# A change to a kernel

A Trainium2 kernel in Tile. Each change is traced through the code before it is run; then its result is given, and at the end why.

## The inputs

From the reference program:

~~~python
D_MODEL = 1024
BATCH = 1
SEQ = 512
DEPTH = 2
DEC_BATCH = 1
DEC_SEQ = 256
PAST_LEN = 128
GRID_W = 64
HEAD_DIM = 64
D_FF = 2752
NORM_EPS = 1e-6
ROPE_THETA = 10000.0
Q_BLOCK = 128
NA_HEADS = 8
NA_WIN_ROWS = 8
NA_WIN_COLS = 16
MLA_HEADS = 8
MLA_Q_RANK = 384
MLA_KV_RANK = 256
MLA_NOPE_DIM = 64
MLA_ROPE_DIM = 32
MLA_V_DIM = 64
GQA_HEADS = 16
GQA_KV_HEADS = 4
N_EVEN = (DEPTH + 1) // 2
N_ODD = DEPTH // 2
NA_WIDTH = NA_HEADS * HEAD_DIM
AB_IN_WIDTH = 3 * NA_WIDTH + MLA_Q_RANK + MLA_KV_RANK + MLA_ROPE_DIM
AB_OUT_WIDTH = NA_WIDTH + MLA_HEADS * MLA_V_DIM
C_OUT_WIDTH = GQA_HEADS * HEAD_DIM
C_IN_WIDTH = C_OUT_WIDTH + 2 * GQA_KV_HEADS * HEAD_DIM
kernel_name = "hybrid_grid_encoder_na_mla_gqa"
_drawn_inputs = setup_inputs
def setup_inputs(seed: int = 0) -> dict:
    key = jax.random.key(seed)
    ks = jax.random.split(key, 24)
    def dense(k, shape, fan_in):
        return jax.random.normal(k, shape, jnp.float32) * (fan_in ** -0.5)
    def gain(k, shape):
        return 1.0 + 0.02 * jax.random.normal(k, shape, jnp.float32)
    return {
        "x_prompt": jax.random.normal(ks[0], (BATCH, SEQ, D_MODEL), jnp.float32),
        "x_sample": jax.random.normal(ks[1], (DEC_BATCH, DEC_SEQ, D_MODEL), jnp.float32),
        "norm_ffn1": gain(ks[2], (DEPTH, D_MODEL)),
        "ffn1_wg": dense(ks[3], (DEPTH, D_MODEL, D_FF), D_MODEL),
        "ffn1_wu": dense(ks[4], (DEPTH, D_MODEL, D_FF), D_MODEL),
        "ffn1_wd": dense(ks[5], (DEPTH, D_FF, D_MODEL), D_FF),
        "norm_mix": gain(ks[6], (DEPTH, D_MODEL)),
        "ab_w_in": dense(ks[7], (N_EVEN, D_MODEL, AB_IN_WIDTH), D_MODEL),
        "ab_na_bias": 0.02 * jax.random.normal(ks[8], (N_EVEN, NA_HEADS, 2 * NA_WIN_ROWS - 1, 2 * NA_WIN_COLS - 1), jnp.float32),
        "ab_q_norm": gain(ks[9], (N_EVEN, MLA_Q_RANK)),
        "ab_w_uq": dense(ks[10], (N_EVEN, MLA_Q_RANK, MLA_HEADS * (MLA_NOPE_DIM + MLA_ROPE_DIM)), MLA_Q_RANK),
        "ab_kv_norm": gain(ks[11], (N_EVEN, MLA_KV_RANK)),
        "ab_w_ukv": dense(ks[12], (N_EVEN, MLA_KV_RANK, MLA_HEADS * (MLA_NOPE_DIM + MLA_V_DIM)), MLA_KV_RANK),
        "ab_w_out": dense(ks[13], (N_EVEN, AB_OUT_WIDTH, D_MODEL), AB_OUT_WIDTH),
        "c_w_in": dense(ks[14], (N_ODD, D_MODEL, C_IN_WIDTH), D_MODEL),
        "c_q_norm": gain(ks[15], (N_ODD, HEAD_DIM)),
        "c_k_norm": gain(ks[16], (N_ODD, HEAD_DIM)),
        "c_w_out": dense(ks[17], (N_ODD, C_OUT_WIDTH, D_MODEL), C_OUT_WIDTH),
        "norm_ffn2": gain(ks[18], (DEPTH, D_MODEL)),
        "ffn2_wg": dense(ks[19], (DEPTH, D_MODEL, D_FF), D_MODEL),
        "ffn2_wu": dense(ks[20], (DEPTH, D_MODEL, D_FF), D_MODEL),
        "ffn2_wd": dense(ks[21], (DEPTH, D_FF, D_MODEL), D_FF),
        "final_norm": gain(ks[22], (D_MODEL,)),
    }
def setup_inputs(seed=0):
    import zlib
    import numpy as np
    out = dict(_drawn_inputs(seed))
    spreads = {}
    factors = {'norm_ffn1': 4.479,
     'norm_mix': 8.0,
     'ab_na_bias': 8.0,
     'ab_q_norm': 8.0,
     'ab_kv_norm': 8.0,
     'c_q_norm': 8.0,
     'c_k_norm': 8.0,
     'norm_ffn2': 5.111,
     'final_norm': 2.825}
    for name, (base, spread) in spreads.items():
        noise = np.random.default_rng([zlib.crc32(name.encode()), seed]).standard_normal(out[name].shape)
        drawn = base * np.exp(spread * noise) if base else spread * noise
        out[name] = __import__('jax').numpy.asarray(drawn.astype(out[name].dtype))
    for name, factor in factors.items():
        out[name] = (out[name] * factor).astype(out[name].dtype)
    return out
~~~

## The kernel

This version passes the check below. Parts that the changes do not touch are left out, as marked.

~~~python
from collections import deque
from contextlib import ExitStack
import numpy as np
import concourse.bass as bass
import concourse.tile as tile
from concourse import mybir
from concourse.masks import make_identity
F32 = mybir.dt.float32
F32R = mybir.dt.float32r
AF = mybir.ActivationFunctionType
ALU = mybir.AluOpType
AX = mybir.AxisListType
E = mybir.EngineType
NOSYNC = mybir.DependencyInfo(mybir.DependencyClass.NoSync, mybir.DependencyReason.DATA)
P = 128
D = 1024
KT = D // P
DFF = 2752
NP_, NS = 512, 256
T = NP_ + NS
TT = T // P
PR, SR, GW = NP_ // 64, NS // 64, 64
EPS = 1e-6
HD = 64
NAH, MH, GH, GKV = 8, 8, 16, 4
# ... lines 26 to 28 left out
TH = T // 2
HALVES = (slice(0, TH), slice(TH, T))
# ... lines 31 to 45 left out
class Weights:
    def __init__(self, k, pool, tag, bufs):
        self.k, self.pool, self.tag, self.bufs = k, pool, tag, bufs
        self.todo, self.raw, self.ready = deque(), deque(), []
# ... lines 50 to 52 left out
    def entry(self, load, prepare):
        self.todo.append((load, prepare))
    def fetch(self, n):
        while len(self.raw) < n and len(self.raw) < len(self.todo):
            self.raw.append(self.todo[len(self.raw)][0]())
    def push(self, i, phases=9):
        while self.todo and len(self.ready) <= i:
            self.fetch(1)
            self.ready.append([0, self.todo.popleft()[1](self.raw.popleft()), None])
        if len(self.ready) <= i:
            return
        r = self.ready[i]
        while r[0] < phases:
            if not hasattr(r[1], "send"):
                r[0], r[2] = 9, r[1]
                break
            try:
                next(r[1])
                r[0] += 1
            except StopIteration as e:
                r[0], r[2] = 9, e.value
# ... lines 74 to 76 left out
    def get(self, ahead=0):
        self.prefetch(1 + ahead)
        return self.ready.pop(0)[2]
class Filler:
    def __init__(self, gen):
        self.gen, self.done, self.credit, self.over = gen, set(), 0.0, False
    def step(self):
# ... lines 84 to 103 left out
class Kernel:
    def __init__(self, tc, ctx, I):
        self.tc, self.nc, self.ctx, self.I = tc, tc.nc, ctx, I
        nc = self.nc
        self.const = ctx.enter_context(tc.tile_pool(name="const", bufs=1))
        self.dram = ctx.enter_context(tc.tile_pool(name="dram", bufs=1, space=bass.MemoryType.DRAM))
# ... lines 110 to 122 left out
        self.wp = ctx.enter_context(tc.tile_pool(name="w", bufs=3))
        self.gu = Weights(self, self.wp, "gu", 4)
        self.side = "right"
        self.anchor = None
        self.hpool = self.xpool = None
    def pool(self, name, bufs=1, side="left", **kw):
        return self.tc.tile_pool(name=name, bufs=bufs, side=side, reuse_waits="tile", **kw)
    def psum_pool(self, name, bufs=1):
        return self.tc.tile_pool(name=name, bufs=bufs, space=bass.MemoryType.PSUM, reuse_waits="tile")
    def other(self):
        return "left" if self.side == "right" else "right"
    def load_weight(self, parts, rows, n):
        raw = self.wp.tile([P, 1024], F32, tag="raw", name="raw")
        for view, src in parts(raw):
# ... lines 137 to 172 left out
        self.xp = p
# ... lines 174 to 179 left out
    def load_x(self, src, psum, stage, gain):
        nc = self.nc
        raws, g = [], None
        for i in range(TT):
# ... lines 184 to 186 left out
            if i == 0:
                g = gain()
            if i in (1, 3):
                self.gu.fetch(i // 2 + 1)
        for i, raw in enumerate(raws):
            c = slice(i * P, (i + 1) * P)
            for half in range(2):
                ps = psum.tile([P, 512], F32, tag="ps", name="ps")
# ... lines 195 to 205 left out
                self.norm_half(0, psum.tile([P, 512], F32, tag="ps", name="ps"), g)
                self.gu.prefetch(2)
        self.rstd(self.ms, 3, TT)
        for q in (1, 0):
            for j in range(KT):
                self.spill(j, q)
        return g
    def raw_stats(self, stage, raw, i):
        if i == 0:
            self.ms = self.const.tile([P, TT], F32, tag="ms", name="ms", bufs=2)
        sq = stage.tile([P, D], F32, name="xsq")
        self.nc.scalar.activation(out=sq, in_=raw, func=AF.Square, accum_out=self.ms[:, i:i + 1])
    def rstd(self, ms, a=0, b=TT, src=None):
        nc = self.nc
        nc.vector.tensor_scalar(out=ms[:, a:b], in0=ms[:, a:b] if src is None else src, scalar1=1.0 / D, scalar2=EPS, op0=ALU.mult, op1=ALU.add)
        nc.gpsimd.tensor_tensor(out=self.rc[:, a:b], in0=ms[:, a:b], in1=self.expo[:, a:b], op=ALU.pow)
    def spread(self, j, gain, q):
        nc = self.nc
        x, h, l = (t[:, j, HALVES[q]] for t in (self.x, self.h, self.l))
        nc.scalar.activation(out=h, in_=x, func=AF.Copy, scale=gain[:, j:j + 1])
        nc.vector.scalar_tensor_tensor(out=l, in0=x, scalar=gain[:, j:j + 1], in1=f32(h), op0=ALU.mult, op1=ALU.subtract)
        self.square(j, q)
    def square(self, j, q):
        nc = self.nc
        c = HALVES[q]
        if j == 0:
            nc.scalar.activation(out=self.ss[:, c], in_=self.x[:, j, c], func=AF.Square)
        else:
            sq = self.xp.tile([P, TH], F32, tag="sq", name="sq", bufs=2)
# ... lines 235 to 241 stand in the diff
    def norm_parts(self, q, ps, gain):
        nc = self.nc
        rr = self.rstd_rows(q, ps)
        x = self.xn[q]
# ... lines 246 to 248 left out
        yield
        for j in range(KT):
            nc.vector.scalar_tensor_tensor(out=x[:, j], in0=self.x[:, j, HALVES[q]], scalar=gain[:, j:j + 1], in1=rr,
                                           op0=ALU.mult, op1=ALU.mult)
            if j % 2:
# ... lines 254 to 256 left out
                pairs.append((hi, lo, x[:, j - 1:j + 1]))
                if len(pairs) > 1:
                    low(*pairs.pop(0))
                    yield
        low(*pairs[0])
    def rstd_cols(self, ps, tiles=range(TT), exact=True):
        nc = self.nc
        a, b = tiles[0], tiles[-1] + 1
        if exact:
            sh = self.xp.tile([P, T], F32R, tag="sq", name="ssh", bufs=2)
            sl = self.xp.tile([P, T], F32R, tag="sq", name="ssl", bufs=2)
# ... lines 268 to 276 left out
        ms = self.const.tile([P, TT], F32, tag="ms", name="ms", bufs=2)
        self.rstd(ms, a, b, ps[:, :2 * TT].rearrange("p (t two) -> p t two", two=2)[:, a:b, 0])
    def rstd_rows(self, q, ps):
        nc = self.nc
        n = TT // 2
# ... lines 282 to 287 left out
        for m, r in enumerate((rh, rl)):
            d = self.xp.tile([P, n, P], F32R, tag="sq", name="diag", bufs=2)
            nc.vector.tensor_tensor(out=d, in0=ident, in1=f32(r).rearrange("p (t o) -> p t o", o=1).broadcast_to([P, n, P]), op=ALU.mult)
            nc.tensor.matmul(ps[:, :TH], self.onesr, d.rearrange("p t c -> p (t c)"), start=m == 0, stop=m == 1)
        return ps[:, :TH]
    def gains(self, name, row):
        g = self.const.tile([P, KT], F32, name=f"g_{name}_{row}")
# ... lines 295 to 297 left out
    NS = 20
    OPS = {1: "b11", 2: "b21", 3: "b22", 4: "t4", 5: "t1", 6: "t2", 7: "t3"}
    def split_high(self, raw, pool=None, tag="gu", bufs=4, n=1024):
# ... lines 301 to 305 left out
    def plan_ffn(self, n, wg, wu, wd):
        nf = DFF // P
        F = self.F[n] = Obj()
        cols = lambda w, t: w.rearrange("(k p) f -> p k f", p=P)[:, :, t * P:(t + 1) * P]
        def both(raw, ws=(wg, wu)):
            r = raw.rearrange("p (k s c) -> p k s c", k=KT, s=2)
            return [(r[:, :, s, :], w.rearrange("(k p) f -> p k f", p=P)[:, :, nf * P:]) for s, w in enumerate(ws)]
        whole = lambda src: lambda raw: [(raw.rearrange("p (k c) -> p k c", k=KT), src)]
# ... lines 314 to 318 left out
        F.tq = [self.dram.tile([7, P, 2, TH], F32, name=f"tq{n}_{q}") for q in range(self.NS // 4)]
        F.rest = [self.dram.tile([P, T], F32, name=f"rest{n}_{q}") for q in range(2)]
        F.wd, F.U = wd, {}
        F.ahead = self.NS // 4 - (n == 0)
        for i in self.DOWN:
            if i == 0:
                self.plan_rest(wd)
                continue
            for q in range(self.NS // 4):
# ... lines 328 to 342 stand in the diff
        c = 4 * q + b - 1
        src = F.wd[:self.NS * P].rearrange("(t p) d -> p t d", p=P)[:, c:c + 3:2, 512 * (a - 1):512 * a]
        self.nc.sync.dma_start(out=tile.rearrange("p (m c) -> p m c", m=2), in_=src)
        return tile
    def plan_down(self, F, i, q):
        tt = self.nc.vector.tensor_tensor
        new = lambda: self.wp.tile([P, 1024], F32, tag="raw", name="raw")
        block = lambda a, b: lambda: self.load_block(new(), F, q, a, b)
# ... lines 351 to 354 left out
        def first():
            F.A[q] = self.load_block(new(), F, q, 1, 1)
            return F.A[q]
        def unit(pick, out=None, a=None, b=None, op=ALU.subtract):
            def gen(raw):
                t = lambda n: raw if n == "raw" else getattr(F, n)[q]
                if out:
                    tt(out=t(out), in0=t(a), in1=t(b), op=op)
                yield
                u = self.split_high(t(pick))
                yield
                self.split_low(t(pick), u)
                return u
            return gen
        self.gu.entry(*{
            1: lambda: (first if q < self.RAW else lambda: stash("A", 1, 1), unit("raw")),
            4: lambda: (lambda: stash("C", 2, 2), unit("C")),
            5: lambda: (block(2, 1), unit("C", "C", "raw", "C", ALU.add)),
            6: lambda: (lambda: None, unit("C", "C", "C", "A")),
            7: lambda: (block(2, 1), unit("raw", "raw", "A", "raw")),
            2: lambda: (block(1, 2), unit("raw", "A", "raw", "C")),
            3: lambda: (lambda: None, unit("A")),
# ... lines 377 to 381 left out
    def mm3h(self, out, wh, wl, xh, xl, start, stop, more=False):
        nc = self.nc
        pairs = [(wh, xh), (wh, xl)] + ([(wl, xh)] if wl is not None else [])
# ... lines 385 to 387 left out
    def ffn(self, n, gain, kind, done, after, final, jobs):
        F = self.F[n]
        other = self.other()
        with ExitStack() as ctx:
            ctx.enter_context(self.tc.manual_schedule(engines={E.PE, E.DVE, E.Activation, E.SP}))
            F.ring = ring = ctx.enter_context(self.pool("ring", side=other))
            F.early = ctx.enter_context(self.pool("early", side=other))
            F.A, F.C = {}, {}
            self.tu = Weights(self, ring, "t", 2)
            self.plan_acts(F, ring)
            with ExitStack() as cb:
                p = cb.enter_context(self.pool("combb", side=other))
                for m in ("b22", "t1", "t2", "t3"):
# ... lines 401 to 421 stand in the diff
            U[t, "a"] = self.split_high(g)
        elif n == 1:
            self.split_low(g, U[t, "a"])
        elif n == 2:
            U[t, "d"] = self.split_high(u[:, H:], F.evac, "gd", 2, H) if t else self.split_high(u[:, H:], n=H)
        elif n == 3:
            self.split_low(u[:, H:], U[t, "d"])
        elif n == 4:
            tt(out=u[:, H:], in0=u[:, :H], in1=u[:, H:], op=ALU.add)
        elif n == 5:
            sub(u[:, :H], g[:, :H], u[:, :H])
        elif n == 6:
            sub(g[:, :H], u[:, H:], g[:, :H])
        elif n == 7:
            sub(g[:, H:], g[:, H:], g[:, :H])
        elif n == 8:
            U[t, "c"] = self.split_high(g)
        elif n == 9:
            self.split_low(g, U[t, "c"])
        elif n == 10:
# ... lines 442 to 448 stand in the diff
        comb = self.comb
        lo, hi = slice(0, KT // 2), slice(KT // 2, KT)
        us = [self.gu.get(2 - i) for i in range(3)]
        H = 512
        tt = nc.vector.tensor_tensor
        U = F.U
        slab = lambda n: F.ring.tile([P, 2, TH], F32, tag="r", name=n, bufs=9)
        def unit(q, i, ks=range(KT), ps=None):
            wh, wl = us[i]
            ps = ps or psum()
            for k in ks:
                w = slice(k * P, (k + 1) * P)
                bh, bl = (t[:, k % 4] for t in comb[f"b{k // 4 + 1}{q + 1}"])
                self.mm3h(ps[:, :TH], wh[:, w], wl[:, w], bh, bl, k == 0, k == KT - 1)
            return ps
        def evict(q, pss, part):
            if part == 0:
                pss.append(slab("rg"))
                nc.scalar.activation(out=pss[3][:, 0], in_=pss[0][:, :TH], func=AF.Silu)
                nc.scalar.activation(out=pss[3][:64, 1], in_=pss[2][:64, :TH], func=AF.Silu)
# ... lines 469 to 475 stand in the diff
                nc.sync.dma_start(out=F.rest[0][:, HALVES[q]], in_=g[:, 0])
            else:
                tt(out=g[:64, 1], in0=g[:64, 1], in1=pss[4][:64], op=ALU.mult)
                nc.sync.dma_start(out=F.rest[1][:64, HALVES[q]], in_=g[:64, 1])
# ... lines 480 to 483 left out
        prep0 = lambda *ns: [self.prep(F, 0, n) for n in ns]
        st = psum()
        ps0 = [unit(0, 0)]
        if self.has_rc:
# ... lines 488 to 499 stand in the diff
        prep0(1)
        high("t1", b(1, 1))
        sub(b(1, 2), b(2, 2), b(1, 2))
        evict(0, ps0, 0)
# ... lines 504 to 510 left out
        evict(0, ps0, 1)
        low("t1", b(1, 1))
        prep0(10)
        def front(n):
            if n == 0:
                prep0(11)
                low("t3", b(1, 2))
                evict(0, ps0, 2)
                evict(1, ps1, 0)
            elif n == 1:
                evict(1, ps1, 1)
                sub(b(2, 1), b(2, 1), b(2, 2))
                comb["t4"] = [cpool.tile([P, KT // 2, TH], F32R, tag=f"bt{q}", name=f"t4{q}") for q in "hl"]
                evict(1, ps1, 2)
                high("t4", b(2, 1))
            elif n == 2:
# ... lines 527 to 532 stand in the diff
            bh, bl = comb[self.OPS[i]]
            for k in range(KT // 2):
                w = slice(o + k * P, o + (k + 1) * P)
                self.mm3h(ps[:, :TH], wh[:, w], wl[:, w], bh[:, k], bl[:, k], first and k == 0, k == KT // 2 - 1, not first)
        def copy(ps, name):
            c = cpool.tile([P, TH], F32, tag=name, name=name, bufs=1)
            nc.scalar.copy(out=c, in_=ps[:, :TH])
            return c
        acts = {}
        def act_up(t, y, g):
            acts[t] = act = slab("act")
            tt(out=act[:, 0], in0=y[:, :TH], in1=g[:, 0], op=ALU.mult)
# ... lines 545 to 564 left out
        def prep(t, *ns):
            for n in ns:
                if t < self.NS:
                    self.prep(F, t, n)
                    if t == self.NS - 1 and n == 0:
                        self.gu.fetch(2)
                elif n == 0:
                    self.gu.fetch(F.ahead)
                    self.tu.fetch(3)
# ... lines 574 to 580 stand in the diff
                if t:
                    act_up(t - 1, *last[:2])
                    act_gate(t - 1, *last[1:][::-1])
                    prep(t, 9, 10)
                g = slab("g")
                product(1, U[t, "a"], 0, y)
                a1 = copy(y, "a1")
                if t:
                    prep(t, 11)
                else:
                    front(0)
                sums(t - 1, 0)
                product(2, U[t, "a"], H, bb)
# ... lines 594 to 630 stand in the diff
            for n in range(4):
                sums(t, n)
    TROW = {1: 0, 2: 1, 3: 2, 5: 3, 6: 4, 7: 5, 4: 6}
    def plan_acts(self, F, ring):
        nc = self.nc
        tu = self.tu
        def load(src, n):
            t = ring.tile([P, T], F32, tag="r", name="traw", bufs=9)
            if n == T:
                nc.sync.dma_start(out=t.rearrange("p (m c) -> p m c", m=2), in_=src)
            elif n > 0:
                nc.sync.dma_start(out=t[:, :n], in_=src)
            else:
                for a in (0, 64):
                    nc.sync.dma_start(out=t[a:a + 64, :-n], in_=src)
            return t
        def split(t, n):
# ... lines 648 to 650 left out
            yield
# ... lines 652 to 654 left out
        for i in self.DOWN + (0,):
            if i == 0:
                c = HALVES[rests]
                rests += 1
                tu.entry(lambda c=c: load(F.rest[0][:, c], TH), lambda t: split(t, TH))
                tu.entry(lambda c=c: load(F.rest[1][:64, c], -TH), lambda t: split(t, TH))
            else:
# ... lines 662 to 673 stand in the diff
            for r, c in {1: [(0, 0)], 4: [(1, 0)], 5: [(1, 1), (0, 1)]}.get(i, []):
                if q < 4:
                    nc.sync.dma_start(out=x[:, 4 * r + q, HALVES[c]], in_=self.xscr[4 * r + q][:, HALVES[c]])
        def add(ps, js, c, w=TH, per=512):
            n = len(js)
            v = ps.rearrange("p (b c) -> p b c", c=per)[:, :n, :w]
            xs = x[:, js[0]:js[0] + n, c]
# ... lines 681 to 694 stand in the diff
                ahead(0)
                reload(i, q)
                if i == 1 and q < self.RAW:
                    a = F.stash.tile([P, 1024], F32, name=f"A{q}")
                    nc.scalar.copy(out=a, in_=F.A[q])
                    F.A[q] = a
                for j in range(4):
                    out = banks[j // 2][:, j % 2 * 512:j % 2 * 512 + TH]
                    for m in range(2):
                        w, c = slice(512 * m + P * j, 512 * m + P * j + P), slice(TH * m, TH * m + TH)
                        self.mm3h(out, wh[:, w], wl[:, w], th[:, c], tl[:, c], first and q + m == 0, q + m == NQ, not first)
                    if j % 2:
                        if q + 1 == NQ:
                            for r, c in self.ADDS[i]:
# ... lines 709 to 718 stand in the diff
                    c = slice(i * P - TH, i * P - TH + P)
                    for j in range(KT):
                        w, o = slice(j * P, (j + 1) * P), ps[:, j * P:(j + 1) * P]
                        self.mm3h(o, wh[:, w], wl[:, w], ah[:, c], al[:, c], True, False)
                        self.mm3h(o, sh[:, w], None, bh[:, c], bl[:, c], False, True)
                    add(ps, range(KT), slice(i * P, (i + 1) * P), P, P)
# ... lines 725 to 738 stand in the diff
                    tu.push(0)
                elif j0 == 4:
                    gu.push(1)
                    gu.push(2, 2)
                if done is not None:
# ... lines 744 to 750 stand in the diff
                continue
# ... lines 752 to 767 stand in the diff
        p = ctx.enter_context(self.pool("fin", side=self.side))
        gb = p.tile([P, D], F32, name="gb")
        nc.sync.dma_start(out=gb, in_=self.I["final_norm"].rearrange("(o d) -> o d", o=1).broadcast_to([P, D]))
        ms = p.tile([P, TT], F32, name="fms")
        def leave(i, ps):
            for j in range(KT):
                nc.tensor.transpose(ps[:, j * P:(j + 1) * P], self.x[:, j, i * P:(i + 1) * P], self.ident)
            y = p.tile([P, D], F32, tag="y", name="y", bufs=3)
            sq = p.tile([P, D], F32, tag="ysq", name="ysq", bufs=2)
            nc.scalar.activation(out=sq, in_=ps, func=AF.Square, accum_out=ms[:, i:i + 1])
# ... lines 778 to 783 left out
    def plan_cols(self, w, segs):
        n = sum(b - a for a, b in segs)
        wv = w.rearrange("(k p) f -> p k f", p=P)
        for half in range(2):
            def parts(raw, half=half):
                r = raw[:, :4 * n].rearrange("p (k c) -> p k c", k=4)
                out, o = [], 0
                for a, b in segs:
                    out.append((r[:, :, o:o + b - a], wv[:, 4 * half:4 * half + 4, a:b]))
                    o += b - a
                return out
            self.gu.plan(parts, P, 4 * n)
    def proj(self, i, us, n, out, k0=0, k1=KT):
        nc = self.nc
        s = slice(i * P, (i + 1) * P)
        for k in range(k0, k1):
# ... lines 800 to 802 left out
            if k == k0 and self.anchor is not None:
                self.tc.add_manual_dep(m.ins, self.anchor.name, NOSYNC, reason="projections between the steps of attention")
            nc.tensor.matmul(out, self.h[:, k, s], wl[:, c], start=False, stop=False)
            nc.tensor.matmul(out, self.l[:, k, s], wh[:, c], start=False, stop=k == KT - 1)
    def tq_bank(self):
        if self.tq_tag is None:
            return self.apsum.tile([P, 512], F32, tag="a", name="tq", bufs=4)
        return self.pj.tile([P, 512], F32, tag=self.tq_tag, name="tq", bufs=1)
    def room(self, need, cap):
        while self.held + need > cap:
            v = self.run_later(-1)
            if isinstance(v, tuple):
                self.fill.done.add(v[1])
# ... lines 816 to 871 left out
    def attention(self, heads, fill, rate, poll, lead=6, pbufs=9, late=False, start_fill=1400):
        nc = self.nc
        pool = self.ap_
        of = pool.tile([P, T], F32, name="of")
        S = [(i, n) for i, h in enumerate(heads) for n in range(h.ns)]
# ... lines 877 to 904 left out
        def s_step():
# ... lines 906 to 919 left out
            src = ps
            if bias is not None:
                for a, b, bt in bias:
                    nc.vector.tensor_tensor(out=pt[:, a:b], in0=ps[:, a:b], in1=bt, op=ALU.add)
                src = pt
# ... lines 925 to 962 left out
        def v_step():
# ... lines 964 to 975 left out
            if n == 0:
                leave(h, outs.pop((i, "s")), [(NP_, 0, NS)])
            if n == h.ns - 1:
                leave(h, outs.pop((i, "p")), [(64, 0, NP_ - 64), (0, NP_ - 64, 64)] if h.rotated else [(0, 0, NP_)])
                poll(h.slot)
            return cost
        def leave(h, o, moves):
# ... lines 983 to 986 left out
            for dst, src, w in moves:
                c, sc = slice(dst, dst + w), slice(src, src + w)
# ... lines 989 to 1010 left out
                c += v_step()
            fill.advance(c * rate)
            poll(None)
# ... lines 1014 to 1030 stand in the diff
            a, m, pad = (0, 31, 0) if o else (7, 16, (w - 31) // 2)
            tv = t[:, o:o + w * rows].rearrange("q (c k) -> q c k", k=rows)
            nc.scalar.copy(out=tv[:, pad + a:pad + a + m], in_=rv[:, a:a + m])
            d = self.dram.tile([rows, NAH, ln, w * rows], F32, name=f"nbd_{name}{w}")
# ... lines 1035 to 1046 stand in the diff
        for m, name in enumerate(("c_q_norm", "c_k_norm")):
            self.after_product(nc.sync.dma_start(out=g[:, m], in_=self.I[name].broadcast_to([P, HD])))
        yield
        nc.vector.tensor_scalar(out=g[:, 0], in0=g[:, 0], scalar1=0.125, scalar2=None, op0=ALU.mult)
        nc.vector.tensor_copy(out=gs[:, :, 0], in_=g)
        nc.vector.tensor_copy(out=gs[:, :, 1, :H2], in_=g[:, :, H2:])
        nc.vector.tensor_copy(out=gs[:, :, 1, H2:], in_=g[:, :, :H2])
        for m, o in enumerate((out, tab)):
            nc.gpsimd.tensor_tensor(out=o, in0=tab, in1=gs[:, m].rearrange("p (o s) d -> p o s d", o=1)
                                    .broadcast_to([P, TT, 2, HD]), op=ALU.mult)
            nc.sync.dma_start(out=self.tabd[:, m], in_=o)
    def after_product(self, op):
        self.tc.add_manual_dep(op.ins, self.last_mm.name, NOSYNC, reason="no haste")
    def load_bias(self, head):
        nc = self.nc
        b = self.bias[head % 2]
        def win(d, rows, width, total, shift, lanes, n):
            base = d[0, head]
            return bass.AP(base.tensor, base.offset + shift * rows,
                           [[(width - 1) * rows, lanes], [NAH * total * width * rows, rows], [1, n]])
        p, pe, s, se = self.nb
        for out, src in ((b[:, 0], win(p, PR, BP, 16, 31 - 8, 16, 256)),
# ... lines 1069 to 1074 left out
            with nc.allow_non_contiguous_dma(reason="windows of the bias table"):
                nc.sync.dma_start(out=out, in_=src)
        return b
    def post_v(self, g):
        def post(pair, v):
            nc = self.nc
            if pair == 0:
                self.nav[g] = self.dram.tile([P, 4, TT, 2 * HD], F32, name=f"nav{g}")
# ... lines 1083 to 1133 left out
    def latent_chunks(self, M):
        nc = self.nc
        for c in range(2):
            us = [self.gu.get() for _ in range(3)]
            for i in range(TT):
# ... lines 1139 to 1158 left out
                done = [(i, ps)]
                if first:
# ... lines 1161 to 1164 left out
                    done = start + done
# ... lines 1166 to 1186 left out
    def split_v(self, hi, lo, i, v):
        nc = self.nc
        src = v.rearrange("p (a d) -> p a d", d=HD)
# ... lines 1190 to 1255 left out
    def out_operand(self, fill, order, bufs, bounce=True):
        nc = self.nc
        self.ot = ExitStack()
        S = Obj()
        S.pool, S.done, S.todo, S.split, S.late, S.polls = None, set(), list(order), deque(), deque(), 0
# ... lines 1261 to 1272 left out
        def split(tail=False):
            _, k, t = S.split.popleft()
# ... lines 1275 to 1317 left out
    def mixer_ab(self):
        nc = self.nc
        k = self
        side = self.other()
        self.nav, self.naq, self.qks = {}, {}, 0
        self.lq, self.clock, self.flip, self.held, self.spare_banks = deque(), 0, 0, 0, False
# ... lines 1324 to 1378 left out
    def open_mla(self, M, ctx, side):
# ... lines 1380 to 1394 left out
        def prep(i):
            c = self.cat[:, i]
            cn = mp.tile([P, QR + KVR], F32, tag="cn", name="cn", bufs=1)
            s = mp.tile([P, 4], F32, tag="cs", name="cs", bufs=3)
            nc.scalar.activation(out=cn[:, :QR], in_=c[:, :QR], func=AF.Square, accum_out=s[:, 0:1])
            nc.scalar.activation(out=cn[:, QR:], in_=c[:, QR:QR + KVR], func=AF.Square, accum_out=s[:, 1:2])
            nc.vector.tensor_scalar(out=s[:, 0:1], in0=s[:, 0:1], scalar1=1.0 / QR, scalar2=EPS, op0=ALU.mult, op1=ALU.add)
            nc.vector.tensor_scalar(out=s[:, 1:2], in0=s[:, 1:2], scalar1=1.0 / KVR, scalar2=EPS, op0=ALU.mult, op1=ALU.add)
            nc.gpsimd.tensor_tensor(out=s[:, 2:4], in0=s[:, 0:2], in1=self.expo[:, 0:2], op=ALU.pow)
            nc.gpsimd.tensor_scalar(out=s[:, 2:3], in0=s[:, 2:3], scalar1=float(MD ** -0.5), scalar2=1.0, op0=ALU.mult, op1=ALU.mult)
            for m, (a, b) in enumerate(((0, QR), (QR, QR + KVR))):
                nc.vector.scalar_tensor_tensor(out=c[:, a:b], in0=c[:, a:b], scalar=s[:, 2 + m:3 + m], in1=gb[:, a:b],
                                               op0=ALU.mult, op1=ALU.mult)
            x = c[:, QR + KVR:]
            r = mp.tile([P, 2, ROPE], F32, tag="krt", name="krt", bufs=2)
            self.rotate(r[:, 0], r[:, 1], x, rope[:, i, 0], rope[:, i, 1], H2)
            nc.vector.tensor_tensor(out=r[:, 0], in0=r[:, 0], in1=r[:, 1], op=ALU.add)
            nc.vector.tensor_copy(out=kr[:, i, 0], in_=r[:, 0])
            nc.vector.tensor_tensor(out=kr[:, i, 1], in0=r[:, 0], in1=f32(kr[:, i, 0]), op=ALU.subtract)
            def transposes():
                tok = slice(i * P, (i + 1) * P)
                for a, b in ((0, NQ), (NQ, NQ + NKV)):
                    ps = gps.tile([P, 512], F32, tag="gt", name="gc", bufs=2)
                    for m in range(a, b):
                        nc.tensor.transpose(ps[:, (m - a) * P:(m - a + 1) * P], c[:, m * P:(m + 1) * P], self.ident)
                    pv = ps.rearrange("p (m t) -> p m t", t=P)[:, :b - a]
                    nc.scalar.copy(out=cth[:, a:b, tok], in_=pv)
                    nc.vector.tensor_tensor(out=ctl[:, a:b, tok], in0=pv, in1=f32(cth[:, a:b, tok]), op=ALU.subtract)
                    yield 330
            self.later(transposes())
        M.prep = prep
# ... lines 1426 to 1521 left out
    def mixer_gqa(self):
        nc = self.nc
        k = self
        side = self.other()
        self.lq, self.clock, self.flip, self.held, self.spare_banks = deque(), 0, 0, 0, True
        H2 = HD // 2
        order = list(range(KT))
        with ExitStack() as ps, ExitStack() as ctx:
            self.pj = ps.enter_context(self.psum_pool("pj"))
            S = Obj()
            S.wait = deque()
            def setup():
# ... lines 1534 to 1540 left out
                S.tab = gp.tile([P, 2, TT, 2, HD], F32, name="tab")
# ... lines 1542 to 1549 left out
            def post_qk(c):
                isk = c is None
                m = 1 if isk else 0
                def post(pair, v):
# ... lines 1554 to 1568 left out
                    S.wait.append(lambda: rope(pair, x, r))
                    if len(S.wait) > 1:
                        S.wait.popleft()()
                def rope(pair, x, r):
# ... lines 1573 to 1584 left out
                    if isk:
                        hls = []
                        for t in range(2):
                            hl = gp.tile([P, 4, 4, HD], F32R, tag="hl", name="hlk", bufs=2)
                            src = a[:, t].rearrange("p h (o d) -> p h o d", o=1).broadcast_to([P, 4, 2, HD])
# ... lines 1590 to 1666 left out
    def plan_out(self, w):
        for j in range(KT):
            self.gu.plan(lambda raw, j=j: [(raw.rearrange("p (k c) -> p k c", k=KT),
                         w.rearrange("(k p) f -> p k f", p=P)[:, :, j * P:(j + 1) * P])], P, 1024)
    def out_proj(self, order):
        nc = self.nc
        self.side = self.other()
        self.open_next("f")
        with self.psum_pool("ops", 4) as psp:
            new = lambda: psp.tile([P, 1024], F32, tag="ps", name="ps")
            for j in range(KT):
                nc.sync.dma_start(out=self.x[:, j], in_=self.xscr[j])
            def part(ps, u, ks):
                for k in ks:
                    c = slice(k * P, (k + 1) * P)
                    for q in range(2):
                        self.mm3h(ps[:, 512 * q:512 * q + TH], u[0][:, c], u[1][:, c], self.o[:, k, 1, HALVES[q]],
                                  self.o[:, k, 0, HALVES[q]], k == order[0], k == order[-1])
            def add(j, q, ps):
                c = HALVES[q]
                nc.vector.tensor_tensor(out=self.x[:, j, c], in0=ps, in1=self.x[:, j, c], op=ALU.add)
                self.done(j, q)
            for js in ([0, 1, 2], [3]):
                us = [self.gu.get(1) for _ in js]
                pss = [new() for _ in js]
                if len(js) > 1:
                    for u, ps in zip(us, pss):
                        part(ps, u, order[:-1])
                    for u, ps in zip(us, pss):
                        part(ps, u, order[-1:])
                else:
                    part(pss[0], us[0], order)
                for j, ps in zip(js, pss):
                    for q in range(2):
                        add(j, q, ps[:, 512 * q:512 * q + TH])
            js = range(4, KT)
            us = [self.gu.get(len(js) - 1 - i) for i in range(len(js))]
            for q in range(2):
                for j, u in zip(js, us):
                    ps = new()
                    for k in order:
                        c = slice(k * P, (k + 1) * P)
                        self.mm3h(ps[:, :TH], u[0][:, c], u[1][:, c], self.o[:, k, 1, HALVES[q]], self.o[:, k, 0, HALVES[q]],
# ... lines 1710 to 1717 stand in the diff
def network(tc, I, O, stages):
    with ExitStack() as ctx:
        k = Kernel(tc, ctx, I)
        k.F = {}
        for n, (kind, name, l) in enumerate(stages):
            if kind == "f":
                k.plan_ffn(n, I[name + "_wg"][l], I[name + "_wu"][l], I[name + "_wd"][l])
            elif kind == "ab":
# ... lines 1726 to 1728 left out
                k.plan_gqa(I["c_w_in"][0])
                k.plan_out(I["c_w_out"][0])
        k.oscr = [k.dram.tile([P, 2, T], F32, name=f"oscr{i}") for i in range(KT)]
        k.xscr = [k.dram.tile([P, T], F32, name=f"xscr{i}") for i in range(KT)]
# ... lines 1733 to 1740 stand in the diff
            return f if stages[n][0] == "f" else mixer
# ... lines 1742 to 1755 stand in the diff
            per = P // rows
            return dram[0].rearrange("(r c) d -> c r d", r=rows)[t * per:(t + 1) * per]
        def final(i):
            return view(O["y_prompt"], NP_, i) if i < NP_ // P else view(O["y_sample"], NS, i - NP_ // P)
        def first(i):
            return view(I["x_prompt"], NP_, i) if i < NP_ // P else view(I["x_sample"], NS, i - NP_ // P)
        with k.psum_pool("lps", 4) as psp, k.pool("load", side=k.other()) as stage:
            g = lambda kind, name, l: k.gains("norm_" + name if kind == "f" else "norm_mix", l)
            with tc.manual_schedule(engines={E.PE, E.DVE, E.Activation}):
                gain = [k.load_x(first, psp, stage, lambda: g(*stages[0]))]
            gain += [g(*s) for s in stages[1:]]
            k.gu.fetch(2)
        k.nb, jobs = [], []
        if any(s[0] == "ab" for s in stages):
            jobs += [lambda m: k.bias_tables(0, m), lambda m: k.bias_tables(1, m)]
        if any(s[0] == "c" for s in stages):
            jobs += [k.rope_tables]
        k.has_rc = True
        for n, (kind, name, l) in enumerate(stages):
            last = n + 1 == len(stages)
            k.done = None if last else done_for(n + 1)
            k.after = None if last else after_for(n + 1)
            if kind == "f":
                k.ffn(n, gain[n], "final" if last else stages[n + 1][0], k.done, k.after, final if last else None, jobs)
                jobs = []
            elif kind == "ab":
# ... lines 1782 to 1796 left out
    arrays, I, O = {}, {}, {}
# ... lines 1798 to 1801 left out
        I[name] = nc.dram_tensor(f"in_{name}_dram", a.shape, mybir.dt.from_np(a.dtype), kind="ExternalInput").ap()
# ... lines 1803 to 1808 left out
~~~

## The check

Each version is built for the chip and then run in the instruction-level simulator with its race detector on. The run must end, and the outputs must be finite and agree with the reference within bounds. A version can fail by a data race, a semaphore race, a deadlock, NaN or inf, wrong values, a read of memory that it has not written, or a refusal by the build. The simulator fills memory that was never written with NaN and refuses most reads of bytes that still belong to an earlier tile. Tile gives a tile its slot at its first write; tiles of one tag take their slots in the order in which the code first writes them, while other ready work may be reordered; a deadlock over slots is found when the kernel is built. The race detector takes semaphore waits and drains, with what follows from them, as order. Queue order serves between TensorE's matmuls and transposes, except in the row-tile case below; on another engine it does not order a compute instruction's write after an earlier compute instruction's read, whatever the distance. It also counts as data races, when nothing orders them, two engines on one PSUM bank and 32-partition quadrant, reads included; two matmuls from different row tiles of one tiling mode into one bank and quadrant; and two Pool instructions in which different Q7 cores both read or both write the same 16 partitions, the cores being counted from each operand's start partition. A wait on an engine's compute instruction covers its earlier compute instructions. Most reads of SBUF or PSUM bytes last written under another tensor's name are refused, padding included.

## Change 1, to the kernel above

~~~diff
--- before.py
+++ after.py
@@ -235,7 +235,7 @@
             nc.scalar.activation(out=sq, in_=self.x[:, j, c], func=AF.Square)
             nc.vector.tensor_tensor(out=self.ss[:, c], in0=self.ss[:, c], in1=sq, op=ALU.add)
     def spill(self, j, q):
-        self.nc.sync.dma_start(out=self.xscr[j][:, HALVES[q]], in_=self.x[:, j, HALVES[q]])
+        self.nc.scalar.dma_start(out=self.xscr[j][:, HALVES[q]], in_=self.x[:, j, HALVES[q]])
     def norm_half(self, q, ps, gain):
         for _ in self.norm_parts(q, ps, gain):
             pass
@@ -328,15 +328,19 @@
                 self.plan_down(F, i, q)
         self.plan_rest(wd)
     def plan_up(self, F, t, views):
+        def load_u():
+            u = F.evac.tile([P, 1024], F32, tag="rawu", name="rawu", bufs=2)
+            for view, src in views[1](u):
+                self.nc.sync.dma_start(out=view, in_=src)
+            return u
         def load():
             g = self.load_weight(views[0], P, 1024)
             if t == 0:
                 return g, self.load_weight(views[1], P, 1024)
-            u = F.evac.tile([P, 1024], F32, tag="rawu", name="rawu", bufs=2)
-            for view, src in views[1](u):
-                self.nc.sync.dma_start(out=view, in_=src)
-            return g, u
+            return g, load_u() if t > 1 else None
         self.gu.entry(load, lambda raw: raw)
+        if t == 1:
+            self.gu.entry(load_u, lambda raw: raw)
     DOWN = (1, 4, 5, 6, 7, 2, 0, 3)
     RAW = 3
     def load_block(self, tile, F, q, a, b):
@@ -401,21 +405,22 @@
                     self.comb[m] = [p.tile([P, KT // 2, TH], F32R, name=f"{m}{q}") for q in "hl"]
                 self.comb["b12"] = [p.tile([P, KT // 2, TH], F32R, tag=f"bt{q}", name=f"b12{q}") for q in "hl"]
                 psp = cb.enter_context(self.psum_pool("fps", 8))
-                self.ffn_up(F, p, psp, gain)
+                self.ffn_up(F, p, psp, gain, jobs)
             self.hpool.close()
             if kind == "final":
                 self.open_x()
                 final = self.open_final(ctx, final)
             else:
                 self.open_next(kind)
-            self.ffn_down(F, ctx, done, after, final, jobs)
+            self.ffn_down(F, ctx, done, after, final)
     def prep(self, F, t, n):
         tt = self.nc.vector.tensor_tensor
         H = 512
         U = F.U
         if n == 0:
             U[t] = self.gu.get()
-            self.gu.fetch(1 if t else 0)
+            if t > 1:
+                self.gu.fetch(1)
         g, u = U[t]
         sub = lambda out, a, b: tt(out=out, in0=a, in1=b, op=ALU.subtract)
         if n == 0:
@@ -442,7 +447,7 @@
             U[t, "b"] = self.split_high(u)
         else:
             self.split_low(u, U[t, "b"])
-    def ffn_up(self, F, cpool, psp, gain):
+    def ffn_up(self, F, cpool, psp, gain, jobs):
         nc = self.nc
         x = self.xn
         psum = lambda: psp.tile([P, 512], F32, tag="ps", name="ps")
@@ -469,7 +474,7 @@
                 return
             g = pss[3]
             if part == 1:
-                pss.append(cpool.tile([P, TH], F32, tag=("u2", "p5")[q], name="ru", bufs=1))
+                pss.append(cpool.tile([P, TH], F32, tag=("u2", "a1")[q], name="ru", bufs=1))
                 nc.vector.tensor_copy(out=pss[4][64:], in_=pss[2][64:, :TH])
                 nc.scalar.copy(out=pss[4][:64], in_=pss[4][64:])
                 tt(out=g[:, 0], in0=pss[1][:, :TH], in1=g[:, 0], op=ALU.mult)
@@ -488,12 +493,11 @@
             self.norm_half(1, st, gain)
             ps0 += [unit(0, 1), unit(0, 2)]
         else:
-            ps = unit(0, 1, range(2))
             self.rstd_cols(st, range(TT // 2, TT), exact=False)
-            ps0.append(unit(0, 1, range(2, KT), ps))
-            ps = unit(0, 2, range(1))
+            ps = unit(0, 1, range(KT - 1))
             self.norm_half(1, st, gain)
-            ps0.append(unit(0, 2, range(1, KT), ps))
+            ps0.append(unit(0, 1, range(KT - 1, KT), ps))
+            ps0.append(unit(0, 2))
         ps1 = [unit(1, i) for i in range(3)]
         prep0(0)
         sub(b(1, 1), b(1, 2), b(1, 1))
@@ -527,6 +531,7 @@
                 low("t4", b(2, 1))
                 self.xpool.close()
                 F.evac = cx.enter_context(self.pool("evac", side=self.side))
+                F.U[1] = U[1][0], self.gu.get()
                 self.gu.fetch(1)
         def product(i, unit, o, ps, first=True):
             wh, wl = unit
@@ -574,7 +579,7 @@
                 elif n in (3, 7):
                     self.gu.push(n // 7)
                     self.tu.push(n // 7)
-        last = None
+        last = running = None
         with ExitStack() as cx:
             for t in range(self.NS):
                 y, bb, c = psum(), psum(), psum()
@@ -594,37 +599,42 @@
                 tt(out=g[:, 0], in0=bb[:, :TH], in1=a1, op=ALU.add)
                 if t:
                     prep(t + 1, 0, 1, 2)
-                else:
-                    front(1)
                 sums(t - 1, 1)
                 product(6, U[t, "c"], 0, y, False)
                 u2 = copy(y, "u2")
                 if t:
                     prep(t + 1, 3, 4)
-                else:
-                    front(2)
                 sums(t - 1, 2)
                 product(5, U[t, "b"], H, c)
                 p5 = copy(c, "p5")
                 if t:
                     prep(t + 1, 5, 6)
                 else:
-                    prep(1, 0, 1, 2, 3)
+                    front(1)
                 sums(t - 1, 3)
                 product(7, U[t, "b"], 0, y, False)
                 tt(out=p5, in0=y[:, :TH], in1=p5, op=ALU.add)
                 if t:
                     prep(t + 1, 7)
                 else:
-                    prep(1, 4, 5, 6, 7)
+                    prep(1, 0, 1)
+                    front(2)
                 product(3, U[t, "c"], H, c, False)
                 if t:
                     prep(t + 1, 8)
+                else:
+                    prep(1, 2, 3, 4, 5, 6, 7)
                 tt(out=g[:, 1], in0=c[:, :TH], in1=u2, op=ALU.add)
                 nc.scalar.activation(out=g, in_=g, func=AF.Silu)
                 product(4, U[t, "d"], 0, y, False)
                 if not t:
                     prep(1, 8)
+                if jobs and t > 2:
+                    if running is None:
+                        running = jobs[0](F.evac)
+                    if next(running, True):
+                        running = None
+                        jobs.pop(0)
                 last = y, g, p5
             act_up(t, *last[:2])
             act_gate(t, *last[1:][::-1])
@@ -662,12 +672,11 @@
                 for q in range(self.NS // 4):
                     tu.entry(lambda i=i, q=q: load(F.tq[q][self.TROW[i]], T), lambda t: split(t, T))
     ADDS = {1: [(0, 0)], 4: [(1, 0)], 5: [(1, 1), (0, 1)], 2: [(0, 0)], 6: [(0, 1)], 7: [(1, 1), (1, 0)], 3: [(0, 1)]}
-    def ffn_down(self, F, ctx, done, after, final, jobs):
+    def ffn_down(self, F, ctx, done, after, final):
         nc = self.nc
         gu, tu, x = self.gu, self.tu, self.x
         NQ = self.NS // 4
         F.stash = ctx.enter_context(self.pool("stash", side=self.other()))
-        misc = ctx.enter_context(self.pool("misc", side=self.other())).tile([P, T], F32, name="misc") if jobs else None
         psp = ctx.enter_context(self.psum_pool("dps", 2))
         new = lambda tag: psp.tile([P, 1024], F32, tag=tag, name=tag)
         def reload(i, q):
@@ -681,14 +690,15 @@
             nc.vector.scalar_tensor_tensor(out=xs, in0=v, scalar=0.5, in1=xs, op0=ALU.mult, op1=ALU.add)
         def ahead(part):
             if part == 0:
-                tu.push(0, 1)
+                tu.push(0)
                 gu.push(1, 2)
                 gu.push(2, 2)
-                tu.push(0)
                 tu.fetch(2)
                 gu.fetch(1)
             else:
                 gu.push(1)
+                tu.push(0)
+                tu.push(1, 1)
         def product(i, banks, first):
             for q in range(NQ):
                 (wh, wl), (th, tl) = gu.get(), tu.get()
@@ -709,10 +719,14 @@
                                 add(banks[j // 2], [4 * r + j - 1, 4 * r + j], HALVES[c])
                         if j == 1:
                             ahead(1)
-                yield q
+                            yield 2 * q
+                yield 2 * q + 1
         def rest(q):
             (wh, wl), (sh, _) = gu.get(), gu.get()
             (ah, al), (bh, bl) = tu.get(), tu.get()
+            if q == 0:
+                tu.fetch(3)
+            gu.fetch(1)
             if q and final is not None:
                 for i in range(TT // 2, TT):
                     ps = new("x")
@@ -725,14 +739,14 @@
                     final(i, new("y"))
                 return
             for j0 in range(0, KT, 2):
-                ps = new("x")
+                ps = new("yyxx"[j0 // 2] if q == 0 else "xxyy"[j0 // 2])
                 for j in (j0, j0 + 1):
                     w, o = slice(j * P, (j + 1) * P), ps[:, (j - j0) * 512:(j - j0) * 512 + TH]
                     self.mm3h(o, wh[:, w], wl[:, w], ah[:, :TH], al[:, :TH], True, False)
                     self.mm3h(o, sh[:, w], None, bh[:, :TH], bl[:, :TH], False, True)
                 add(ps, (j0, j0 + 1), HALVES[q])
                 if q and j0 == 2 and after is not None:
-                    after(9, None)
+                    after(10, None)
                 if j0 == 0:
                     gu.push(0)
                     gu.push(1, 2)
@@ -744,7 +758,6 @@
                     done(j0, q)
                     done(j0 + 1, q)
         chain = [new("y") for _ in range(2)]
-        running = None
         for i in self.DOWN:
             if i == 0:
                 rest(0)
@@ -752,16 +765,11 @@
             banks = chain if i in (1, 6, 7) else [new("y" if i == 3 else "x") for _ in range(2)]
             for q in product(i, banks, i not in (6, 7)):
                 if i == 3:
-                    if final is not None and q > 0 and q < 4:
-                        final(q - 1, new("x"))
+                    if final is not None:
+                        if q in (3, 5, 7):
+                            final((q - 3) // 2, new("x"))
                     elif after is not None:
                         after(q, lambda: new("x"))
-                elif jobs and q % 2 == 0:
-                    if running is None:
-                        running = jobs[0](misc)
-                    if next(running, True):
-                        running = None
-                        jobs.pop(0)
         rest(1)
     def open_final(self, ctx, out):
         nc = self.nc
@@ -1014,17 +1022,17 @@
         while vq:
             v_step()
             poll(None)
-    def bias_tables(self, n, misc):
+    def bias_tables(self, n, pool):
         nc = self.nc
         name, rows, width, lanes = (("p", PR, BP, 16), ("s", SR, BS, 32))[n]
         cells = 31 * rows
-        raw = misc[:rows * NAH, :cells]
+        raw = pool.tile([P, T], F32, tag="misc", name="misc", bufs=1)[:rows * NAH, :cells]
         for r in range(rows):
             d = nc.sync.dma_start(out=raw[r * NAH:(r + 1) * NAH],
                                   in_=self.I["ab_na_bias"][0][:, 7 - r:7 - r + rows].rearrange("h a c -> h (a c)"))
             self.after_product(d)
         rv = raw.rearrange("q (a c) -> q c a", a=rows)
-        t = self.xp.tile([P, T], F32, tag="sq", name="nb", bufs=2)[:rows * NAH]
+        t = pool.tile([P, T], F32, tag="tab", name="nb", bufs=2)[:rows * NAH]
         self.after_product(nc.gpsimd.memset(t[:, :width * rows], NEG))
         yield
         for w, ln, o in ((width, lanes, 0), (31, 8, width * rows)):
@@ -1035,12 +1043,13 @@
             nc.sync.dma_start(out=d.rearrange("r h l x -> (r h) l x"),
                               in_=t[:, o:o + w * rows].rearrange("q (o x) -> q o x", o=1).broadcast_to([rows * NAH, ln, w * rows]))
             self.nb.append(d)
-    def rope_tables(self, misc):
+    def rope_tables(self, pool):
         nc = self.nc
         H2 = HD // 2
         self.tabd = self.dram.tile([P, 2, TT, 2, HD], F32, name="tabd")
-        tab, out = (self.xp.tile([P, T], F32, tag="sq", name="tab", bufs=2).rearrange("p (t s d) -> p t s d", t=TT, s=2)
+        tab, out = (pool.tile([P, T], F32, tag="tab", name="tab", bufs=2).rearrange("p (t s d) -> p t s d", t=TT, s=2)
                     for _ in range(2))
+        misc = pool.tile([P, T], F32, tag="misc", name="misc", bufs=1)
         g = misc[:, :2 * HD].rearrange("p (m d) -> p m d", m=2)
         gs = misc[:, 2 * HD:6 * HD].rearrange("p (m s d) -> p m s d", m=2, s=2)
         self.after_product(nc.sync.dma_start(out=tab, in_=self.I["rope_c"]))
@@ -1710,8 +1719,9 @@
                                   k == order[0], k == order[-1])
                     add(j, q, ps[:, :TH])
                     if q:
-                        self.after(j - 4, new)
-            self.after(9, new)
+                        for step in ((0, 1, 2), (3, 4), (5, 6), (7, 9))[j - 4]:
+                            self.after(step, new)
+            self.after(10, new)
         self.ot.close()
 class Obj:
     pass
@@ -1733,8 +1743,8 @@
         k.open_next("f", True)
         def done_for(n):
             def f(j, q):
+                k.square(j, q)
                 k.spill(j, q)
-                k.square(j, q)
             def mixer(j, q):
                 k.spread(j, gain[n], q)
                 k.spill(j, q)
@@ -1742,14 +1752,16 @@
         def after_for(n):
             parts = []
             def f(step, psum):
-                if step == 0:
+                if step == 2:
                     k.rstd_cols(psum(), range(TT // 2), exact=False)
-                elif step == 1:
+                elif step == 4:
                     parts.append(k.norm_parts(0, psum(), gain[n]))
-                for p in parts:
-                    for _ in p:
-                        if step < 9:
-                            break
+                    next(parts[0])
+                elif step in (5, 7, 9):
+                    next(parts[0])
+                elif step == 10:
+                    for _ in parts[0]:
+                        pass
             return f if stages[n][0] == "f" else None
         def view(dram, n, t):
             rows = n // GW
~~~

### Trace

1. The hunks, in order.
 - `spill` moves from the SP queue to the Activation queue; buffers are `x` and `xscr`.
 - `plan_up` splits tile 1's load in two: `(g, None)`, then `load_u` from `F.evac` tag `rawu`.
 - `ffn`/`ffn_up`/`ffn_down`: `jobs` moves from down to up; the `misc` pool goes.
 - `prep` fetches only for t > 1.
 - `ru` for q=1 takes tag `a1` instead of `p5`.
 - The `else` branch splits unit (0,1) at k=7.
 - `front(2)` gets tile 1's u; `front(1)`, `front(2)` and tile 1's preps move later in trip 0.
 - Jobs run at t > 2 in `F.evac`.
 - `ahead` shifts the `tu` pushes; `product` yields twice per q; `rest` fetches and alternates PSUM tags.
 - `final`/`after` step numbers change in `ffn_down`, `out_proj` and `after_for`; `square` precedes `spill`.

2. `spill`. It reads `self.x[:, j, HALVES[q]]` and writes the DRAM tile `xscr[j]`. Does the later reload on SP still wait? Both ends are tiles, so the write-then-read dependency gets a semaphore whichever queue issues. There is no cast, so an Activation-issued plain copy is legal; the Trainium skill's DMA page lists ACT as an HWDGE issuer. The spill waits for the write of x that precedes it in code (a DVE add, or in `load_x` a copy), so no cycle appears. `square` only reads x, so swapping it with the spill changes no value.

3. The queue of loads. Could `load_u` run before `F.evac` exists? Units: `self.gu.get(2 - i)` prefetches 3, 2, 1, so nothing beyond the three units. `prep0(0)` gets entry t=0 and fetches nothing. `prep(1, 0, 1)` in trip 0 gets `(g, None)`; `t > 1` is false, so no fetch. `g, u = U[t]` gives u=None, and n=0 and 1 touch only g. Then `front(2)` closes `xpool`, opens `evac`, and runs `F.U[1] = U[1][0], self.gu.get()`: ready is empty, `push(0)` fetches the next todo, which is `load_u`. The following `gu.fetch(1)` loads t=2 (g in `raw`, u in `rawu`). n=2..7 of tile 1 come after that and find u. `rest` and network-level fetches reach at most a few entries ahead, among the units or t=0, not this entry.

4. Slots of `raw` (3) and `gu` (4). Tile 0 holds two raws and tile 1 one; tile 2's g needs a slot of tile 0, whose last read is n=11 in `front(0)`, already issued. `gu`: a0, d0, c0, b0 occupy four; a of tile 1 needs a0's, last read by product 2, which precedes `prep(1, 0, 1)`. Tile 1's d lies in `gd` of evac. c of tile 1 is made by `prep(1, 8)` after product 4, as before the edit, with c0 and b0 already consumed by products 3 and 7.

5. Tag `a1`, one buffer. `copy(y, "a1")` writes it before `front(0)`; the reader is `tt(out=g[:, 0], in0=bb[:, :TH], in1=a1` . `front(1)` now stands after that line and after the p5 copy, so `ru` for q=1 finds `a1` released while p5 is live. `evict(1, ps1, 2)` ends ru's life inside `front(1)`, and the next `a1` is written in trip 1. For q=0, `u2` is released in `front(0)`, before `copy(y, "u2")`.

6. PSUM in trip 0. st 1, ps0 3, ps1 3, y makes 8. ps0's banks are read out by `evict(0, ps0, 1)` before the loop, and st is done, so bb and c find banks although ps1[1] and ps1[2] stay held until the later `front(1)`. Trip 1's y, bb, c follow those evictions. The `else` branch passes the same ps for k 0..6 and 7, with start at 0 and stop at 7; the norm matmuls in between go to the bank of st. The accumulation group therefore survives.

7. t4. `high("t4")` is now in `front(1)` and `low("t4")` in `front(2)`. Is product 4 ahead of either? It is last in the trip. The `bt` slot was b12's, last read by `unit(1, …)` before the loop. t3's low part is in `front(0)`, ahead of product 7. All operands are complete before use.

8. Jobs. Each generator shows one yield, so two steps; three jobs need six steps, t=3..8 of 3..19. `next(running, True)` returns None at the yield and True at the end. misc, one buffer: the `raw` readers of job 0 (`nc.scalar.copy`) precede job 1's load. `tab`, two buffers: nb p, nb s, then tab and out; each is released by a table-out DMA issued earlier in code. The rows read (64 or 32) are all loaded by the r loop, `t[:, :width * rows]` is memset in step one, and the `31 * rows` columns behind it are written whole by `nc.scalar.copy`. Evac outlives t=8, and its close is covered by tile dependencies.

9. Space. Evac gains 3072 + 2·3072 = 9216 bytes during the first ffn, after `xpool` is gone; down loses 3072. The content of `xpool` is in lines left out, so the total cannot be formed.

10. `ahead`. Part 0 completes ready[0]; part 1 adds `tu.push(1, 1)`, a third operand. Where does its slot come from? The lines of `split` are left out. If only two pairs exist, the first-phase write waits for the current product's j=2,3 matmuls, later in code. Do those need anything behind the stalled instruction? They read wh, wl, th, tl, all prepared, and write banks whose earlier readers stand earlier in code; nothing from later Activation or SP work. Then a wait arises without a cycle. If the ring's nine serve, two current, two next, at most two raws and one new high make seven. After the last entry `len(self.ready) <= i` returns.

11. PSUM tags in down: x and y, two tiles of two banks each. Chain y,y ends with i=7's adds; i=2 uses x,x. `rest(0)` "yyxx": y,y free from the chain, x,x after i=2's adds. i=3 takes y,y from the first two. During i=3 `after`/`final` use x. `rest(1)` "xxyy": x,x, then y,y after i=3's adds. Is an x still held by `rr` then? That is settled by the count in the next step.

12. Generator counts. i=3 gives steps 0..9. `norm_parts` yields after `rstd_rows`, then at j=3, 5, 7: four yields. Calls at 4, 5, 7, 9 are four `next`, with no StopIteration; step 9 has read rr for j=7, so the x tile is free before `rest(1)`. Step 10 drains the remaining `low`. Half 0 of x is final after `rest(0)`, ahead of i=3, whose ADDS is (0,1), half 1; step 2 sets rc before step 4 uses it. In `out_proj`, tuples (0,1,2), (3,4), (5,6), (7,9) then 10 hit the same steps, all at q=1, when half 0 is complete; rr holds one of four tiles.

13. `final` at q = 3, 5, 7 gives 0, 1, 2: token tiles of half 0, complete after `rest(0)`. The transposes between j=1 and j=2 write another tile; each j has a bank of its own, so no group is disturbed. `tu.fetch(3)` in `rest(0)` brings the raws to three, beside at most four operands and a new pair: nine slots.

14. Weighing. The riskiest new access is tile 1's u in `F.evac`, closed by `F.U[1] = U[1][0], self.gu.get()` standing after the pool opens and before n=2. The early third `tu` operand closes because the matmuls it waits for depend on nothing behind it. What remains open is evac's space and the unseen `split`. The forecast is a pass.

Verdict before the run: it passes the check (chance of passing: 83 in 100).

### Result

The version passed the check.

## Why change 1 passed

A near version deadlocked:

~~~text
DeadlockException: Deadlock detected!
Tile ru_627 (needed by I-628, InstTensorCopy from kernel.py::478) is waiting for a slot of tag 'p5' of pool 'combb' (bufs=1); all of that tag's slots are held by p5_625.
If the tiles on a line above must be live at the same time, raise bufs= for their tag or give some of them another tag.
  line 1816, in kernel: with tile.TileContext(nc, schedule_with_timeline_sim=True) as tc:
~~~

From that version to this one:

~~~diff
--- before.py
+++ after.py
@@ -475,5 +475,5 @@
             g = pss[3]
             if part == 1:
-                pss.append(cpool.tile([P, TH], F32, tag=("u2", "p5")[q], name="ru", bufs=1))
+                pss.append(cpool.tile([P, TH], F32, tag=("u2", "a1")[q], name="ru", bufs=1))
                 nc.vector.tensor_copy(out=pss[4][64:], in_=pss[2][64:, :TH])
                 nc.scalar.copy(out=pss[4][:64], in_=pss[4][64:])
@@ -533,4 +533,5 @@
                 F.evac = cx.enter_context(self.pool("evac", side=self.side))
                 F.U[1] = U[1][0], self.gu.get()
+                self.gu.fetch(1)
         def product(i, unit, o, ps, first=True):
             wh, wl = unit
~~~

The most fragile place is the slot for `ru` of half 1. This change moves `front(1)` from before `u2 = copy(y, "u2")` to after `p5 = copy(c, "p5")` in trip 0, so `evict(1, ps1, 1)` now first writes `ru` when tile 0's p5 already holds tag `p5`, which has one buffer. That p5 is still needed by `tt(out=p5, in0=y[:, :TH], in1=p5, op=ALU.add)` later in the trip, and it passes through `last` to `act_gate(t - 1, *last[1:][::-1])` in trip 1. Under `manual_schedule`, which lists DVE, that add comes behind `ru`'s first copy on the same engine, so the slot could never be freed.

The near version kept `("u2", "p5")[q]`. Its message names exactly this: `ru_627` waits for tag 'p5' of 'combb', held by `p5_625`.

`("u2", "a1")[q]` keeps it right. In trip 0 `a1` is last read by `tt(out=g[:, 0], in0=bb[:, :TH], in1=a1, op=ALU.add)`, which stands before `front(1)`. `evict(1, ps1, 2)` reads `ru` for the last time inside that call, and the next `a1` comes in trip 1. The deciding rule, one live tile per slot of a tag with first writes in code order, comes from the message and the text of the check.

The trace in hindsight. The forecast was right. Step 5 decided it: it put `front(1)` after the p5 copy and found `a1` released "while p5 is live", the exact conflict of the near version. One step is false. Step 13 says "The transposes between j=1 and j=2 write another tile", but `final` runs at 3, 5 and 7, which come from `yield 2 * q + 1` after the j loop; only even values fall after j=1. Step 10 rested on the unseen `split` and a conditional count of ring slots, and step 9 left the space total open. The result settles both doubts for the build and the simulator; no chip run was made.

To carry over. When a call is moved past the first write of a single-buffer tag that its helper also uses, find that tile's last reader, including one carried into the next trip, and check that the helper's tag is free at the new place.
